# A change to a kernel

A Trainium2 kernel in Tile. Each change is traced through the code before it is run; then its result is given, and at the end why.

## The inputs

From the reference program:

~~~python
D_MODEL = 1024
BATCH = 1
SEQ = 256
DEPTH = 2
N_A_LAYERS = DEPTH // 2
N_B_LAYERS = DEPTH - N_A_LAYERS
CONV_WIDTH = 3
FFN_HIDDEN = -(-8 * D_MODEL // (3 * 256)) * 256
N_HEADS = 16
N_KV_GROUPS = 4
HEADS_PER_GROUP = N_HEADS // N_KV_GROUPS
HEAD_DIM = 64
L_CMP = 32
D_CMP = 16
L_SLC = 64
N_SEL = 16
WINDOW = 512
CMP_HIDDEN = 256
Q_BLOCK = 64
N_KV_SETS = 6
RMS_EPS = 1e-5
NEG_INF = -1e30
FORCE_BONUS = 1e4
DEPTH_2 = 1
ATTN_WIDTH = D_MODEL // 2
ATTN_HEAD_DIM = 64
N_ATTN_HEADS = ATTN_WIDTH // ATTN_HEAD_DIM
MLSTM_WIDTH = D_MODEL - ATTN_WIDTH
N_MLSTM_HEADS = 4
MLSTM_HEAD_DIM = MLSTM_WIDTH // N_MLSTM_HEADS
MLSTM_CHUNK = 64
CONV_WIDTH_2 = 4
DILATED_PATTERNS = ((128, 1), (512, 4), (2048, 16))
ATTN_BLOCK = 128
ATTN_SCALE = ATTN_HEAD_DIM ** -0.5
D_FF = ((8 * D_MODEL // 3 + 255) // 256) * 256
N_MOD = 6
RMS_EPS_2 = 1e-6
IN_COLS = sum(IN_SPLITS)
_drawn_inputs = setup_inputs
def setup_inputs(seed=0):
    out = dict(first_inputs(seed))
    for name, value in second_inputs(seed + 1).items():
        if name != "x":
            out[name + "_2"] = value
    return out
def setup_inputs(seed=0):
    import zlib
    import numpy as np
    out = dict(_drawn_inputs(seed))
    spreads = {}
    factors = {'kv_norm': 7.14,
     'cmp_pe_k': 8.0,
     'cmp_pe_v': 8.0,
     'b_norm': 8.0,
     'f_norm': 2.959,
     'g_mix_2': 4.337,
     'b_conv_2': 64.0,
     'b_igate_2': 200.0,
     'q_norm_g_2': 8.0,
     'k_norm_g_2': 8.0,
     'mlstm_norm_g_2': 19.65,
     'g_ffn_2': 4.078}
    for name, (base, spread) in spreads.items():
        noise = np.random.default_rng([zlib.crc32(name.encode()), seed]).standard_normal(out[name].shape)
        drawn = base * np.exp(spread * noise) if base else spread * noise
        out[name] = __import__('jax').numpy.asarray(drawn.astype(out[name].dtype))
    for name, factor in factors.items():
        out[name] = (out[name] * factor).astype(out[name].dtype)
    return out
~~~

## The kernel

This version passes the check below.

~~~python
import math
from contextlib import ExitStack
import numpy as np
import concourse.bass as bass
import concourse.tile as tile
from concourse import mybir
from concourse._compat import with_exitstack
F32 = mybir.dt.float32
F32R = mybir.dt.float32r
AF = mybir.ActivationFunctionType
OP = mybir.AluOpType
AX = mybir.AxisListType
T, D, F = 256, 1024, 2816
NJ = F // 256
NEG = -1.0e30
SLOPES = [2.0 ** (-8.0 * (h + 1) / 16.0) for h in range(16)]
CFG = dict(raw=4, hl=10, xt=4, s4=6, s2=13, s1=10, mm=2, acc=4, tp=2, cmph=1, q01=2, q21=6, lag1=2, lag2=3,
           ada0=5, adas=1, mch=(6, 3, 4, 7, 5), ach=(0, 1, 2), mlag=(0, 1, 2), alag=(0, 1, 2), dnx=3, mpos=0,
           ptd=0, wch=(4, 5, 6, 7, 0, 1, 2, 3), pab=(6, 3), kvp=1, qp=1, cmpo=(0, 1))
def _pieces():
    p = [("a_in", c, h) for c in (2, 4, 3, 5, 0, 1) for h in range(2)]
    p += [("a_out", c, h) for c in range(2) for h in range(2)]
    for j in range(NJ):
        p += [("gu0", j, h) for h in range(2)] + [("dn0", j, 0)]
    p += [("kv", c, h) for c in range(3) for h in range(2)]
    p += [("w1k", 0, h) for h in range(2)] + [("w1v", 0, h) for h in range(2)]
    p += [("qg", c, h) for c in range(3) for h in range(2)]
    p += [("wo", c, h) for c in range(2) for h in range(2)]
    for j in range(NJ):
        p += [("gu1", j, h) for h in range(2)] + [("dn1", j, 0)]
    p += [("ada", c, h) for c in range(12) for h in range(2)]
    p += [("w_in", c, h) for c in range(8) for h in range(2)]
    p += [("w_out", c, h) for c in range(2) for h in range(2)]
    for j in range(NJ):
        p += [("gu2", j, h) for h in range(2)] + [("dn2", j, 0)]
    return {k: i for i, k in enumerate(p)}
PIECES = _pieces()
WIDTH = {("qg", 1): 304, ("qg", 2): 256, ("w_in", 6): 264, ("w_in", 7): 256}
Q_ORDER = [4 * (2 * (c // 4) + s) + c % 4 for c in range(8) for s in range(2)]
_COLS = [("a_norm", 8), ("f_norm0", 8), ("kv_norm", 8), ("b_norm", 8), ("f_norm1", 8), ("g_mix", 8),
         ("g_ffn", 8), ("a_conv", 24), ("w_conv", 32), ("b_conv", 8), ("mlstm_g", 4), ("q_g", 1),
         ("k_g", 1), ("cT", 8), ("pe_k", 16), ("pe_v", 16), ("b_if", 8)]
COL = {}
_o = 0
for _n, _w in _COLS:
    COL[_n] = slice(_o, _o + _w)
    _o += _w
NCOL = _o
_TABS = [("ident", 128), ("ones", 128), ("R", 256), ("lnc", 256), ("mask", 256), ("triu", 256),
         ("Rc", 32), ("slope", 16), ("qscale", 8)]
TAB = {}
_o = 0
for _n, _w in _TABS:
    TAB[_n] = slice(_o, _o + _w)
    _o += _w
NTAB = _o
def _tables():
    t = np.zeros((128, NTAB), np.float32)
    q = np.arange(128)[:, None]
    k = np.arange(256)[None, :]
    t[:, TAB["ident"]] = np.eye(128)
    t[:, TAB["ones"]] = 1.0
    dist = q + 128 - k
    t[:, TAB["R"]] = np.where(dist >= 0, -dist, NEG)
    c = ((dist >= 0) & (dist <= 128)) * 1.0 + ((dist >= 0) & (dist % 4 == 0)) + ((dist >= 0) & (dist % 16 == 0))
    t[:, TAB["lnc"]] = np.where(c > 0, np.log(np.maximum(c, 1.0)), NEG)
    t[:, TAB["mask"]] = np.where(k >= q, 0.0, NEG)
    t[:, TAB["triu"]] = (k >= q) * 1.0
    rc = np.full((128, 2, 16), NEG)
    n = np.arange(15)[None, :]
    for b in range(2):
        tt = q + 128 * b
        rc[:, b, :15] = np.where(16 * n + 31 <= tt, 16 * n + 15.5 - tt, NEG)
    t[:, TAB["Rc"]] = rc.reshape(128, 32)
    t[:, TAB["slope"]] = np.array([SLOPES[h] for h in Q_ORDER])[None, :]
    for cc in range(8):
        for s in range(2):
            t[s * 64:(s + 1) * 64, TAB["qscale"].start + cc] = 0.125 / SLOPES[Q_ORDER[2 * cc + s]]
    return t
class Net:
    def __init__(self, ctx, tc, wall, cols, tabs, w2, rows, x, out, stop=99, cfg=None):
        self.tc, self.nc = tc, tc.nc
        self.wall, self.rows, self.xin, self.out, self.stop = wall, rows, x, out, stop
        cfg = dict(CFG, **(cfg or {}))
        nc = self.nc
        e = ctx.enter_context
        self.cn = e(tc.tile_pool(name="cn", bufs=1))
        self.wp = e(tc.tile_pool(name="wp", bufs=1))
        self.ac = e(tc.tile_pool(name="ac", bufs=1))
        self.ps = e(tc.tile_pool(name="ps", bufs=1, space=bass.MemoryType.PSUM))
        self.cfg = cfg
        self.cache, self.rawc = {}, {}
        self.x = [self.cn.tile([128, D], F32, name=f"x{b}") for b in range(2)]
        self.ident = self.cn.tile([128, 128], F32, name="ident")
        nc.scalar.dma_start(self.ident, tabs[:, :128])
        self.cols = self.cn.tile([128, NCOL], F32, name="cols")
        nc.scalar.dma_start(self.cols, cols)
        for b in range(2):
            for h in range(2):
                nc.sync.dma_start(self.x[b][:, h * 512:(h + 1) * 512],
                                  x[b * 128:(b + 1) * 128, h * 512:(h + 1) * 512])
            if b == 0:
                self.raw(("a_in", 2, 0), 0)
                self.raw(("a_in", 2, 0), 1)
        self.tabs = self.cn.tile([128, NTAB - 128], F32, name="tabs")
        self.tabs_in = tabs
        self.w2_in = w2
        self.mhalf = self.cn.tile([128, 8], F32, name="mhalf")
        nc.gpsimd.memset(self.mhalf, -0.5)
    def tab(self, n):
        s = TAB[n]
        return self.tabs[:, s.start - 128:s.stop - 128]
    def col(self, n, i=None, m=1):
        s = COL[n]
        return self.cols[:, s] if i is None else self.cols[:, s.start + i:s.start + i + m]
    def s4(self, name, shape=None, dt=F32):
        return self.ac.tile([128, 1056] if shape is None else shape, dt, name=name, tag="s4", bufs=self.cfg["s4"])
    def s2(self, name, shape=None, dt=F32):
        return self.ac.tile([128, 512] if shape is None else shape, dt, name=name, tag="s2", bufs=self.cfg["s2"])
    def s1(self, name, shape=None, dt=F32):
        return self.ac.tile([128, 256] if shape is None else shape, dt, name=name, tag="s1", bufs=self.cfg["s1"])
    def sm(self, name, w, bufs=4):
        return self.ac.tile([128, w], F32, name=name, tag=f"sm_{name}", bufs=bufs)
    def xt(self, name):
        return self.ac.tile([128, 8, 128], F32R, name=name, tag="xt", bufs=self.cfg["xt"])
    def pm(self, shape=None):
        return self.ps.tile(shape or [128, 512], F32, name="pm", tag="pm", bufs=self.cfg["mm"])
    def pa(self, shape=None):
        return self.ps.tile(shape or [128, 512], F32, name="pa", tag="pa", bufs=self.cfg["acc"])
    def pt(self, shape=None):
        return self.ps.tile(shape or [128, 4, 128], F32, name="pt", tag="pt", bufs=self.cfg["tp"])
    def raw(self, key, sub):
        k = key + (sub,)
        if k not in self.rawc:
            n = 2 * WIDTH.get(key[:2], 512)
            t = self.wp.tile([128, n], F32, name="raw", tag="raw", bufs=self.cfg["raw"])
            self.nc.sync.dma_start(t, self.wall[PIECES[key]][:, sub * n:(sub + 1) * n])
            self.rawc[k] = t
        return self.rawc[k]
    def split(self, hi, lo, src):
        return self.nc.scalar.copy(hi, src), self.nc.vector.tensor_sub(lo, src, hi.bitcast(F32))
    def w(self, key, sub):
        k = key + (sub,)
        if k not in self.cache:
            n = 2 * WIDTH.get(key[:2], 512)
            r = self.raw(key, sub)
            if key[0] in ("dn0", "dn1") and 2 * NJ - 4 <= 2 * key[1] + sub < 2 * NJ - 4 + self.cfg["dnx"]:
                hi, lo = self.s4("hi4", [128, n], F32R), self.s4("lo4", [128, n], F32R)
            else:
                hi = self.wp.tile([128, n], F32R, name="hi", tag="hi", bufs=self.cfg["hl"])
                lo = self.wp.tile([128, n], F32R, name="lo", tag="lo", bufs=self.cfg["hl"])
            gain = {"kv": "kv_norm", "qg": "b_norm"}.get(key[0])
            if gain is None:
                self.split(hi, lo, r)
            else:
                for i in range(2):
                    s = slice(i * n // 2, (i + 1) * n // 2)
                    g = self.col(gain, 4 * key[2] + 2 * sub + i)
                    self.nc.scalar.activation(hi[:, s], r[:, s], AF.Copy, scale=g)
                    self.nc.vector.scalar_tensor_tensor(lo[:, s], r[:, s], g, hi[:, s].bitcast(F32), op0=OP.mult,
                                                        op1=OP.subtract)
            self.cache[k] = (hi, lo)
        return self.cache[k]
    def mm3(self, ps, xh, xl, wh, wl, start, stop):
        mm = self.nc.tensor.matmul
        mm(ps, xh, wh, start=start, stop=False)
        mm(ps, xh, wl, start=False, stop=False)
        mm(ps, xl, wh, start=False, stop=stop)
    def proj(self, ps, x, wname, c, kts=range(8), ends=(0, 7)):
        xh, xl = x
        n = WIDTH.get((wname, c), 512)
        for kt in kts:
            hi, lo = self.w((wname, c, kt // 4), (kt % 4) // 2)
            o = (kt % 2) * n
            self.mm3(ps, xh[:, kt, :], xl[:, kt, :], hi[:, o:o + n], lo[:, o:o + n], kt == ends[0], kt == ends[1])
    def pipeline(self, items, stages, lags, hooks={}):
        for i in range(len(items) + lags[-1]):
            if i in hooks:
                hooks[i]()
            for f, lag in zip(stages, lags):
                if 0 <= i - lag < len(items):
                    f(*items[i - lag])
    def rstd_of(self, parts, eps):
        nc = self.nc
        t = self.sm("ms", 1)
        nc.vector.tensor_scalar(t, parts[:, 0:1], parts[:, 1:2], eps, op0=OP.add, op1=OP.add)
        r = self.sm("rstd", 1, bufs=8)
        nc.gpsimd.tensor_tensor(r, t, self.mhalf[:, 0:1], op=OP.pow)
        return r
    def squares(self, b, parts, h):
        j = self.s2("sqj")
        self.nc.scalar.activation(j, self.x[b][:, h * 512:(h + 1) * 512], AF.Square, scale=1.0 / 32.0,
                                  accum_out=parts[:, h:h + 1])
    def transposed(self, src4, evac):
        p = self.pt()
        for i, s in enumerate(src4):
            self.nc.tensor.transpose(p[:, i, :], s, self.ident)
        return evac(p)
    def xT_half(self, b, h, dst, gain=None, src=None, affine=None):
        nc = self.nc
        src = self.x[b] if src is None else src
        p = self.pt()
        for i in range(4):
            k = h * 4 + i
            o = (i if src is not self.x[b] else k) * 128
            nc.tensor.transpose(p[:, i, :], src[:, o:o + 128], self.ident)
        hl = [d[:, h * 4:h * 4 + 4, :] for d in dst]
        if gain is None and affine is None:
            return self.split(*hl, p)
        t = self.s2("xg", [128, 4, 128])
        if affine is None:
            nc.vector.tensor_mul(t, p, gain[:, h * 4:h * 4 + 4].unsqueeze(2).to_broadcast([128, 4, 128]))
        else:
            for i in range(4):
                k = h * 4 + i
                if i % 2:
                    nc.scalar.activation(t[:, i, :], p[:, i, :], AF.Identity, scale=affine[0][:, k:k + 1],
                                         bias=affine[1][:, k:k + 1])
                else:
                    nc.vector.tensor_scalar(t[:, i, :], p[:, i, :], affine[0][:, k:k + 1], affine[1][:, k:k + 1],
                                            op0=OP.mult, op1=OP.add)
        return self.split(*hl, t)
    def norm(self, gain, eps, post=None):
        X, R, parts = {}, {}, {}
        def after(b, h, bank):
            if h == 0:
                X[b] = self.xt("xh"), self.xt("xl")
                parts[b] = self.sm("parts", 2)
            xs = self.x[b][:, h * 512:(h + 1) * 512]
            if bank is not None:
                self.nc.vector.tensor_add(xs, xs, bank)
            self.xT_half(b, h, X[b], gain)
            self.squares(b, parts[b], h)
            if h == 1:
                r = self.rstd_of(parts[b], eps)
                R[b] = post(r) if post else r
        return after, X, R
    def norm_mod(self, aff, eps, gate=None, fin=None):
        nc = self.nc
        X, parts, later = {}, {}, []
        def after(b, h, bank):
            if h == 0:
                parts[b] = self.sm("parts4", 4)
            hs = slice(h * 512, (h + 1) * 512)
            xs = self.x[b][:, hs]
            if gate is None:
                nc.vector.tensor_add(xs, xs, bank)
            else:
                t = self.s2("gy")
                nc.vector.tensor_mul(t, bank, gate[:, hs])
                nc.vector.tensor_add(xs, xs, t)
            self.squares(b, parts[b][:, :2], h)
            if fin is not None:
                nc.vector.tensor_mul(xs, xs, fin[h])
                self.squares(b, parts[b][:, 2:], h)
            if h == 0:
                return
            if fin is None:
                rr = self.rstd_of(parts[b], eps)
            else:
                t, u = self.sm("ms", 1), self.sm("ms", 1)
                nc.vector.tensor_scalar(t, parts[b][:, 0:1], parts[b][:, 1:2], eps, op0=OP.add, op1=OP.add)
                nc.vector.scalar_tensor_tensor(u, t, 1.0e-6, parts[b][:, 2:3], op0=OP.mult, op1=OP.add)
                nc.vector.tensor_add(u, u, parts[b][:, 3:4])
                rr, r = self.sm("rstd", 1, bufs=8), self.sm("rstd", 1, bufs=8)
                nc.gpsimd.tensor_tensor(rr, u, self.mhalf[:, 0:1], op=OP.pow)
                nc.gpsimd.tensor_tensor(r, t, self.mhalf[:, 0:1], op=OP.pow)
            X[b] = self.xt("xh"), self.xt("xl")
            for k in range(2):
                ks = slice(k * 512, (k + 1) * 512)
                xn = self.s2("xn")
                nc.vector.tensor_scalar(xn, self.x[b][:, ks], rr, None, op0=OP.mult)
                self.marks = self.xT_half(b, k, X[b], src=xn, affine=aff)
            if fin is not None:
                later.append((b, r))
        def finish():
            for b, r in later:
                nc.vector.tensor_scalar(self.x[b], self.x[b], r, None, op0=OP.mult)
        return after, X, finish
    def ffn(self, layer, x, rs, after, between=None):
        nc = self.nc
        acc = [[self.pa() for _ in range(2)] for _ in range(2)]
        hts = {}
        def gu(b, j):
            p = self.pm()
            self.proj(p, x[b], f"gu{layer}", j)
            sg, h = self.s1("sg"), self.s1("hh")
            if rs is None:
                nc.scalar.activation(sg, p[:, :256], AF.Silu)
                nc.vector.tensor_mul(h, sg, p[:, 256:])
            else:
                nc.scalar.activation(sg, p[:, :256], AF.Silu, scale=rs[b])
                nc.vector.scalar_tensor_tensor(h, sg, rs[b], p[:, 256:], op0=OP.mult, op1=OP.mult)
            q = self.pt([128, 2, 128])
            for i in range(2):
                nc.tensor.transpose(q[:, i, :], h[:, i * 128:(i + 1) * 128], self.ident)
            hh, hl = self.s1("hth", [128, 2, 128], F32R), self.s1("htl", [128, 2, 128], F32R)
            self.split(hh, hl, q)
            hts[b, j] = (hh, hl)
        def dn(b, j):
            hh, hl = hts.pop((b, j))
            last = j == NJ - 1
            for n, i in ((0, 0), (0, 1), (1, 0), (1, 1)) if last else ((0, 0), (1, 0), (0, 1), (1, 1)):
                hi, lo = self.w((f"dn{layer}", j, 0), i)
                self.mm3(acc[b][n], hh[:, i, :], hl[:, i, :], hi[:, n * 512:(n + 1) * 512],
                         lo[:, n * 512:(n + 1) * 512], j == 0 and i == 0, last and i == 1)
                if last and i == 1:
                    after(b, n, acc[b][n])
        for j in range(NJ):
            gu(0, j)
            if j:
                dn(0, j - 1)
            if j == NJ - 1:
                dn(0, j)
            gu(1, j)
            if j:
                dn(1, j - 1)
            if between:
                between(j)
        dn(1, NJ - 1)
    def mixer_a(self, after):
        nc = self.nc
        def post(r):
            r2 = self.sm("r2", 1)
            nc.vector.tensor_mul(r2, r, r)
            return r, r2
        first, X, RS = self.norm(self.col("a_norm"), 1e-5, post)
        for b in range(2):
            for h in range(2):
                first(b, h, None)
        nc.scalar.dma_start(self.tabs, self.tabs_in[:, 128:])
        cvT = [self.s4(f"cvT{h}", [128, 4, 258]) for h in range(2)]
        for h in range(2):
            nc.gpsimd.memset(cvT[h][:, :, 0:2], 0.0)
        csb = {}
        Y = [(self.xt("yh"), self.xt("yl")) for b in range(2)]
        us = {}
        def conv(b, h):
            u = self.s2("u", [128, 4, 128])
            for i in range(4):
                k = h * 4 + i
                s = 128 * b
                nc.vector.tensor_scalar(u[:, i, :], cvT[h][:, i, s:s + 128], self.col("a_conv", k), None, op0=OP.mult)
                for j in (1, 2):
                    nc.vector.scalar_tensor_tensor(u[:, i, :], cvT[h][:, i, s + j:s + j + 128],
                                                   self.col("a_conv", 8 * j + k), u[:, i, :], op0=OP.mult, op1=OP.add)
            us[b, h] = u
        for c in (2, 4, 3, 5, 0, 1):
            for b in range(2):
                p = self.pm() if b else self.pa()
                self.proj(p, X[b], "a_in", c)
                h = c % 2
                if c in (2, 3):
                    t = self.s2("csb")
                    nc.scalar.activation(t, p, AF.Copy, scale=RS[b][1])
                    csb[b] = t
                elif c in (4, 5):
                    cv = self.s2("cv")
                    nc.vector.tensor_mul(cv, p, csb[b])
                    q = self.pt()
                    for i in range(4):
                        nc.tensor.transpose(q[:, i, :], cv[:, i * 128:(i + 1) * 128], self.ident)
                    nc.scalar.copy(cvT[h][:, :, 2 + 128 * b:130 + 128 * b], q)
                    conv(b, h)
                else:
                    t = self.s2("bsb")
                    nc.scalar.activation(t, p, AF.Copy, scale=RS[b][0])
                    q = self.pt()
                    for i in range(4):
                        nc.tensor.transpose(q[:, i, :], t[:, i * 128:(i + 1) * 128], self.ident)
                    y = self.s2("y", [128, 4, 128])
                    nc.vector.tensor_mul(y, q, us[b, h])
                    self.split(Y[b][0][:, h * 4:h * 4 + 4, :], Y[b][1][:, h * 4:h * 4 + 4, :], y)
        self.outproj(Y, "a_out", after)
    def outproj(self, Y, name, after):
        for c in range(2):
            for b in range(2):
                p = self.pa()
                self.proj(p, Y[b], name, c)
                after(b, c, p)
    def nsa(self, X, R, after):
        nc, cf = self.nc, self.cfg
        tp, cp = nc.tensor.transpose, nc.scalar.copy
        XD = [self.s4("xd", [128, 4, 240]) for _ in range(2)]
        KT = self.s4("kT", [128, 2, 2, 256])
        V = [self.s2("v", [128, 2, 256]) for _ in range(2)]
        QT = {}
        w2 = self.s2("w2", [128, 2, 2, 128])
        nc.scalar.dma_start(w2, self.w2_in)
        for c in range(3):
            for b in range(2):
                p = self.pm() if b or not cf["kvp"] else self.pa()
                self.proj(p, X[b], "kv", c)
                if c == 0:
                    for s in range(2):
                        t = self.s2("dup", [128, 4, 2, 64])
                        nc.scalar.activation(t, p[:, s * 256:(s + 1) * 256].rearrange("p (g d) -> p g d", g=4)
                                             .unsqueeze(2).to_broadcast([128, 4, 2, 64]), AF.Copy, scale=R[b])
                        q = self.pt()
                        for g in range(4):
                            tp(q[:, g, :], t[:, g].rearrange("p a d -> p (a d)"), self.ident)
                        pe = self.col("pe_k" if s == 0 else "pe_v")
                        for half in range(2):
                            hs = slice(half * 64, half * 64 + 64)
                            lo = max(0, 128 * b - 16 * half)
                            hi = min(240, 128 * b + 128 - 16 * half)
                            o = lo - (128 * b - 16 * half)
                            m = (hi - lo) // 16
                            nc.vector.tensor_add(
                                XD[s][hs, :, lo:hi].rearrange("p g (n l) -> p g n l", l=16),
                                q[hs, :, o:o + hi - lo].rearrange("p g (n l) -> p g n l", l=16),
                                pe[hs].unsqueeze(1).unsqueeze(1).to_broadcast([64, 4, m, 16]))
                else:
                    i = c - 1
                    t = self.s2("ksb", [128, 256])
                    nc.scalar.activation(t, p[:, :256], AF.Copy, scale=R[b])
                    nc.vector.tensor_scalar(V[b][:, i, :], p[:, 256:], R[b], None, op0=OP.mult)
                    q = self.pt([128, 2, 128])
                    for g in range(2):
                        tp(q[:, g, :], t[:, g * 128:(g + 1) * 128], self.ident)
                    cp(KT[:, :, i, b * 128:(b + 1) * 128], q)
        KC = self.sm("kc", 64, bufs=1)
        VC = self.s2("vc", [128, 2, 2, 128])
        nc.gpsimd.memset(KC, 0.0)
        nc.gpsimd.memset(VC, 0.0)
        def compress(s):
            xh, xl = self.s4("xdh", [128, 960], F32R), self.s4("xdl", [128, 960], F32R)
            self.split(xh, xl, XD[s].rearrange("p g t -> p (g t)"))
            hp = self.pm([128, 256])
            for l in range(16):
                hi, lo = self.w(("w1k" if s == 0 else "w1v", 0, l // 8), (l % 8) // 4)
                o = (l % 4) * 256
                self.mm3(hp[:60, :], xh[:, l::16], xl[:, l::16], hi[:, o:o + 256], lo[:, o:o + 256], l == 0, l == 15)
            th, hid = self.s1("cth"), self.s1("chid")
            nc.scalar.activation(th[:60, :], hp[:60, :], AF.Tanh, scale=0.5)
            nc.vector.tensor_scalar(th[:60, :], th[:60, :], 0.5, 0.5, op0=OP.mult, op1=OP.add)
            nc.vector.tensor_mul(hid[:60, :], th[:60, :], hp[:60, :])
            q = self.pt([128, 2, 60])
            for hh in range(2):
                tp(q[:, hh, :], hid[:60, hh * 128:(hh + 1) * 128], self.ident[:60, :60])
            h3 = self.sm("hidT", 120, bufs=2).rearrange("p (a c) -> p a c", a=2)
            cp(h3, q)
            if s == 0:
                kp = self.pm([128, 60])
                for hh in range(2):
                    nc.tensor.matmul(kp, w2[:, 0, hh, :], h3[:, hh, :], start=hh == 0, stop=hh == 1)
                for k in range(2):
                    ks = slice(k * 64, (k + 1) * 64)
                    nc.vector.tensor_copy(KC[ks].rearrange("p (a s n) -> p a s n", a=2, s=2)[:, :, k, :15],
                                          kp[ks].rearrange("p (a s n) -> p a s n", a=2, s=2)[:, :, k])
            else:
                vr = self.s2("vr", [128, 2, 2, 2, 2, 32])
                nc.gpsimd.memset(vr, 0.0)
                for hh in range(2):
                    nc.vector.tensor_copy(vr[:, hh, :, :, :, :15],
                                          h3[:, hh].rearrange("p (a s n) -> p a s n", a=2, s=2).unsqueeze(2)
                                          .to_broadcast([128, 2, 2, 2, 15]))
                vp = self.pm([128, 2, 64])
                for a in range(2):
                    for hh in range(2):
                        nc.tensor.matmul(vp[:, a, :], vr[:, hh, a].rearrange("p c s n -> p (c s n)"),
                                         w2[:, 1, hh, :64], start=hh == 0, stop=hh == 1)
                for c2 in range(2):
                    for k in range(2):
                        ps = slice(c2 * 64 + k * 32, c2 * 64 + k * 32 + 32)
                        nc.vector.tensor_copy(VC[ps, :, c2, k * 64:(k + 1) * 64], vp[ps])
        GE = {}
        def query(c, b):
            if c == 1:
                QT[b] = self.s4("qT", [128, 8, 128])
            p = self.pm() if b or not cf["qp"] else self.pa()
            self.proj(p[:, :WIDTH.get(("qg", c), 512)], X[b], "qg", c)
            if c == 1:
                nr = self.sm("nr", 1)
                nc.vector.tensor_scalar(nr, R[b], -1.0, None, op0=OP.mult)
                e = self.sm("ge", 48, bufs=2)
                nc.scalar.activation(e, p[:, 256:304], AF.Exp, scale=nr)
                nc.vector.tensor_scalar(e, e, 1.0, None, op0=OP.add)
                GE[b] = e.rearrange("p (h c) -> p h c", c=3)
            n, k = (4, 0) if c == 0 else (2, 2 + 2 * c)
            t = self.s2("qsb")
            nc.scalar.activation(t[:, :n * 128], p[:, :n * 128], AF.Copy, scale=R[b])
            q = self.pt()
            for i in range(n):
                tp(q[:, i, :], t[:, i * 128:(i + 1) * 128], self.ident)
            nc.vector.tensor_mul(QT[b][:, k:k + n, :], q[:, :n], self.tab("qscale")[:, k:k + n]
                                 .unsqueeze(2).to_broadcast([128, n, 128]))
        query(1, 0)
        compress(0)
        query(1, 1)
        query(0, 0)
        compress(1)
        query(2, 0)
        Y, PCT = {}, {}
        def cmp_branch(b):
            sp = self.pa([128, 8, 2, 16])
            for c in range(8):
                nc.tensor.matmul(sp[:, c], QT[b][:, c, :], KC[:, (c // 4) * 32:(c // 4) * 32 + 32],
                                 start=True, stop=True)
            sc = self.s1("sc", [128, 16, 15])
            Rc = self.tab("Rc").rearrange("p (b n) -> p b n", b=2)[:, b, :15]
            nc.vector.tensor_add(sc, sp.rearrange("p c s n -> p (c s) n")[:, :, :15],
                                 Rc.unsqueeze(1).to_broadcast([128, 16, 15]))
            nc.vector.tensor_mul(sc, sc, self.tab("slope").unsqueeze(2).to_broadcast([128, 16, 15]))
            mx = self.sm("cmx", 16)
            nc.vector.tensor_reduce(mx, sc, AX.X, OP.max)
            nc.vector.tensor_scalar(mx, mx, -1.0e20, None, op0=OP.max)
            nc.vector.tensor_sub(sc, sc, mx.unsqueeze(2).to_broadcast([128, 16, 15]))
            nc.scalar.activation(sc, sc, AF.Exp)
            sw = self.sm("csw", 16)
            nc.vector.tensor_reduce(sw, sc, AX.X, OP.add)
            nc.vector.tensor_scalar(sw, sw, 1.0e-30, None, op0=OP.max)
            nc.vector.tensor_mul(sw, sw, GE[b][:, :, 0])
            nc.vector.reciprocal(sw, sw)
            pc = self.s2("pc", [128, 4, 4, 32])
            nc.gpsimd.memset(pc, 0.0)
            nc.vector.tensor_mul(pc.rearrange("p g i n -> p (g i) n")[:, :, :15], sc,
                                 sw.unsqueeze(2).to_broadcast([128, 16, 15]))
            q = self.pt()
            for g in range(4):
                tp(q[:, g, :], pc[:, g].rearrange("p i n -> p (i n)"), self.ident)
            PCT[b] = self.s2("pcT", [128, 4, 128])
            cp(PCT[b], q)
        for b in range(2):
            nk = 128 * (b + 1)
            Y[b] = (self.xt("oh"), self.xt("ol"))
            ops, st = {}, {}
            def scores(c, s, b=b, nk=nk):
                h = 4 * (2 * (c // 4) + s) + c % 4
                hs = slice(s * 64, s * 64 + 64)
                sp = self.pa([128, 2, nk])
                nc.tensor.matmul(sp, QT[b][hs, c, :], KT[hs, c // 4, :, :nk], start=True, stop=True)
                P = self.s2("P", [128, 2, nk])
                nm, sums = self.sm("nm", 2), self.sm("sums", 2)
                Rt = self.tab("R")[:, 256 - nk:]
                for r in range(2):
                    nc.vector.tensor_tensor_reduce(P[:, r, :], sp[:, r, :], Rt, -SLOPES[h], 3.0e38, OP.add,
                                                   OP.min, nm[:, r:r + 1])
                    nc.scalar.activation(P[:, r, :], P[:, r, :], AF.Exp, bias=nm[:, r:r + 1], scale=-1.0,
                                         accum_out=sums[:, r:r + 1])
                nc.vector.tensor_mul(sums, sums, GE[b][:, 2 * c + s, 1:3])
                nc.vector.reciprocal(sums, sums)
                for r in range(2):
                    nc.vector.tensor_scalar(P[:, r, :], P[:, r, :], sums[:, r:r + 1], None, op0=OP.mult)
                st[c, s] = P
            def turn(c, s, b=b):
                P, nb = st[c, s], b + 1
                q = self.pt([128, 2, nb, 128])
                for r in range(2):
                    for k in range(nb):
                        tp(q[:, r, k, :], P[:, r, k * 128:(k + 1) * 128], self.ident)
                PT = self.s2("PT", [128, 2, nb, 128])
                cp(PT, q)
                st[c, s] = PT
            def values(c, s, b=b):
                g, i, nb, PT = 2 * (c // 4) + s, c % 4, b + 1, st.pop((c, s))
                if c % 4 == 0 and s == 0:
                    ops[0] = self.pm([128, 4, 128])
                o = ops[0][s * 64:s * 64 + 64, i, :]
                for r in range(2):
                    for k in range(nb):
                        nc.tensor.matmul(o, V[k][:, r, g * 64:(g + 1) * 64], PT[:, r, k, :],
                                         start=r == 0 and k == 0, stop=False, skip_group_check=True)
                if s == 1:
                    nc.tensor.matmul(ops[0][:, i, :], VC[:, c // 4, c % 2, :], PCT[b][:, c // 2, :], start=False,
                                     stop=True, skip_group_check=True)
                if i == 3 and s == 1:
                    cs = slice(c - 3, c + 1)
                    self.split(Y[b][0][:, cs, :], Y[b][1][:, cs, :], ops[0])
            hooks = {cf["cmph"]: lambda b=b: cmp_branch(b)}
            if b == 0:
                hooks[cf["q01"]] = lambda: query(0, 1)
                hooks[cf["q21"]] = lambda: query(2, 1)
            self.pipeline([(c, s) for c in range(8) for s in range(2)], (scores, turn, values),
                          (0, cf["lag1"], cf["lag2"]), hooks)
        self.outproj(Y, "wo", after)
    def ada_setup(self):
        nc = self.nc
        t = self.sm("cs0", 8, bufs=1)
        self.cs = self.sm("cs", 8, bufs=1)
        nc.scalar.activation(t, self.col("cT"), AF.Tanh, scale=0.5)
        nc.vector.tensor_scalar(t, t, 0.5, 0.5, op0=OP.mult, op1=OP.add)
        nc.vector.tensor_mul(self.cs, t, self.col("cT"))
        self.mod = self.sm("mod", 48, bufs=1)
        self.gt = [self.cn.tile([128, D], F32, name=f"gt{i}") for i in range(2)]
    def ada(self, n):
        nc = self.nc
        acc = self.s2("ada")
        nc.gpsimd.memset(acc, 0.0)
        nc.scalar.dma_start(acc[0:1, :], self.rows[0:1, D + n * 512:D + (n + 1) * 512])
        for k in range(8):
            r = self.raw(("ada", n, k // 4), (k % 4) // 2)
            nc.vector.scalar_tensor_tensor(acc, r[:, (k % 2) * 512:(k % 2) * 512 + 512], self.cs[:, k:k + 1], acc,
                                           op0=OP.mult, op1=OP.add)
        part, h = divmod(n, 2)
        p = self.pt([128, 512])
        if part in (2, 5):
            nc.tensor.matmul(p, self.tab("ones"), acc, start=True, stop=True)
            nc.scalar.copy(self.gt[part // 3][:, h * 512:(h + 1) * 512], p)
        else:
            for j in range(4):
                nc.tensor.matmul(p[:, j:j + 1], acc[:, j * 128:(j + 1) * 128], self.tab("ones")[:, 0:1],
                                 start=True, stop=True)
            nc.vector.tensor_copy(self.mod[:, n * 4:n * 4 + 4], p[:, :4])
    def affine(self, shift, scale, gain):
        g = self.sm("G", 8, bufs=2)
        self.nc.vector.tensor_scalar(g, self.mod[:, scale * 8:scale * 8 + 8], 1.0, None, op0=OP.add)
        self.nc.vector.tensor_mul(g, g, gain)
        return g, self.mod[:, shift * 8:shift * 8 + 8]
    def mixer_b(self, X, after, finish):
        nc = self.nc
        tp, cp, mm = nc.tensor.transpose, nc.scalar.copy, nc.tensor.matmul
        V = nc.vector
        marks = self.marks
        gi, sp = {}, {}
        def gates(b, p):
            gi[b] = self.sm("gi", 8, bufs=2)
            V.tensor_add(gi[b], p, self.col("b_if"))
        def softplus(b):
            f = gi[b][:, 4:8]
            e, u, d, l = (self.sm(n, 4, bufs=2) for n in ("ge_", "gu_", "gd_", "gl_"))
            V.scalar_tensor_tensor(d, f, -1.0, f, op0=OP.mult, op1=OP.max)
            nc.scalar.activation(e, d, AF.Exp, scale=-1.0)
            V.tensor_scalar(u, e, 1.0, None, op0=OP.add)
            nc.scalar.activation(l, u, AF.Ln)
            V.tensor_scalar(d, u, -1.0, None, op0=OP.add)
            V.tensor_sub(d, e, d)
            V.reciprocal(u, u)
            V.tensor_mul(d, d, u)
            V.tensor_add(l, l, d)
            V.tensor_scalar(d, f, -1.0, 0.0, op0=OP.mult, op1=OP.max)
            sp[b] = self.sm("sp", 4, bufs=2)
            V.tensor_add(sp[b], l, d)
        nM, ac, eG = self.s1("nM"), self.sm("acol", 8, bufs=1), self.sm("eG", 8, bufs=1)
        def gate_rows():
            triu = self.tab("triu")
            rp = self.pa([128, 2, 256])
            for kind in range(2):
                for b in range(2):
                    o = rp[0:4, kind, b * 128:(b + 1) * 128]
                    if kind == 0:
                        mm(o, gi[b][:, 0:4], self.ident, start=True, stop=False)
                    for k in range(b + 1):
                        mm(o, sp[k], triu[:, (b - k) * 128:(b - k) * 128 + 128], start=kind == 1 and k == 0, stop=k == b)
            bufs = [self.s2(f"scan{i}") for i in range(3)]
            for t in bufs:
                nc.gpsimd.memset(t[0:4, 0:128], 0.0)
            V.tensor_copy(bufs[0][0:4, 128:384], rp[0:4, 0, :])
            src = 0
            for i in range(8):
                d = 1 << i
                dst = 1 + i % 2
                V.tensor_max(bufs[dst][0:4, 128:384], bufs[src][0:4, 128:384], bufs[src][0:4, 128 - d:384 - d])
                src = dst
            M = bufs[src][0:4, 128:384]
            G = self.s1("G")
            V.tensor_scalar(nM[0:4, :], M, -1.0, None, op0=OP.mult)
            V.tensor_add(G[0:4, :], rp[0:4, 1, :], nM[0:4, :])
            q = self.pt([128, 2, 2, 4])
            for b in range(2):
                tp(q[:, 0, b, :], bufs[0][0:4, 128 + b * 128:256 + b * 128], self.ident[0:4, 0:4])
                tp(q[:, 1, b, :], G[0:4, b * 128:(b + 1) * 128], self.ident[0:4, 0:4])
            V.tensor_copy(ac, q[:, 0].rearrange("p a b -> p (a b)"))
            nc.scalar.activation(eG, q[:, 1].rearrange("p a b -> p (a b)"), AF.Exp)
        CI = [self.s4(f"ci{i}", [128, 4, 259]) for i in range(2)]
        QK = [self.s4(f"qk{i}", [128, 4, 256]) for i in range(2)]
        QA, KA = self.s4("qa", [128, 4, 256]), self.s4("ka", [128, 4, 256])
        for i in range(2):
            nc.gpsimd.memset(CI[i][:, :, 0:3], 0.0)
        qgs = self.sm("qgs", 1, bufs=1)
        V.tensor_scalar(qgs, self.col("q_g"), 0.125, None, op0=OP.mult)
        VA, VM, OG = {}, {}, {}
        Y = [(self.xt("zh"), self.xt("zl")) for b in range(2)]
        def conv(b, i):
            u = self.s2("cu", [128, 4, 128])
            s = 128 * b
            for k in range(4):
                f = 4 * i + k
                V.tensor_scalar(u[:, k, :], CI[i][:, k, s:s + 128], self.col("w_conv", f), self.col("b_conv", f),
                                op0=OP.mult, op1=OP.add)
                for j in (1, 2, 3):
                    V.scalar_tensor_tensor(u[:, k, :], CI[i][:, k, s + j:s + j + 128], self.col("w_conv", 8 * j + f),
                                           u[:, k, :], op0=OP.mult, op1=OP.add)
            nc.scalar.activation(QK[i][:, :, s:s + 128], u, AF.Silu)
        ml = {}
        def heads(b, pr):
            nb = b + 1
            tb = slice(b * 128, (b + 1) * 128)
            for hh in range(2):
                h = 2 * pr + hh
                ss = self.pa([128, 2, 2, 128])
                for k in range(nb):
                    mm(ss[:, 0, k, :], QK[1][:, h, k * 128:(k + 1) * 128], QK[0][:, h, tb], start=True, stop=True)
                mm(ss[:, 1, 0, :], self.ident[0:4, h:h + 1].to_broadcast([4, 128]), nM[0:4, tb], start=True, stop=True)
                Dt = self.s1("Dt", [128, 2, 128])
                V.tensor_add(Dt[:, b, :], ss[:, 1, 0, :], self.tab("mask")[:, :128])
                if b:
                    nc.scalar.activation(Dt[:, 0, :], ss[:, 1, 0, :], AF.Exp, bias=ac[:, h:h + 1])
                nc.scalar.activation(Dt[:, b, :], Dt[:, b, :], AF.Exp, bias=ac[:, 4 * b + h:4 * b + h + 1])
                SD = self.s1("SD", [128, 2, 128])
                V.scalar_tensor_tensor(SD[:, :nb], ss[:, 0, :nb], 128 ** -0.5, Dt[:, :nb], op0=OP.mult,
                                       op1=OP.mult)
                ml[b, h] = SD
        def mix(b, pr):
            nb = b + 1
            ph = self.pa([128, 2, 130])
            ml[b, pr, "ph"] = ph
            for hh in range(2):
                h = 2 * pr + hh
                for k in range(nb):
                    mm(ph[:, hh, :129], ml[b, h][:, k, :], VM[k][:, h, :129], start=k == 0, stop=k == nb - 1)
            den, s2 = self.sm("den", 2), self.sm("ssq", 2)
            V.tensor_scalar(s2, ph[:, :, 128], -1.0, None, op0=OP.mult)
            V.tensor_max(den, ph[:, :, 128], s2)
            V.tensor_max(den, den, eG[:, 4 * b + 2 * pr:4 * b + 2 * pr + 2])
            V.reciprocal(den, den)
            for hh in range(2):
                j = self.s1("sqh", [128, 128])
                nc.scalar.activation(j, ph[:, hh, :128], AF.Square, scale=den[:, hh:hh + 1],
                                     accum_out=s2[:, hh:hh + 1])
            V.tensor_scalar(s2, s2, 1.0 / 128.0, 1.0e-6, op0=OP.mult, op1=OP.add)
            rr = self.sm("rr", 2)
            nc.gpsimd.tensor_tensor(rr, s2, self.mhalf[:, 0:2], op=OP.pow)
            V.scalar_tensor_tensor(rr, rr, 0.5, den, op0=OP.mult, op1=OP.mult)
            hm = self.s1("hm", [128, 2, 128])
            for hh in range(2):
                h = 2 * pr + hh
                V.scalar_tensor_tensor(hm[:, hh, :], ph[:, hh, :128], rr[:, hh:hh + 1],
                                       OG[b][:, h * 128:(h + 1) * 128], op0=OP.mult, op1=OP.mult)
            ml[b, pr] = hm
        def turn_m(b, pr):
            q = self.pt([128, 2, 128])
            for hh in range(2):
                tp(q[:, hh, :], ml[b, pr][:, hh, :], self.ident)
            ht = self.s1("hmT", [128, 2, 128])
            V.tensor_mul(ht, q, self.col("mlstm_g")[:, 2 * pr:2 * pr + 2].unsqueeze(2).to_broadcast([128, 2, 128]))
            fs = slice(4 + 2 * pr, 6 + 2 * pr)
            self.split(Y[b][0][:, fs, :], Y[b][1][:, fs, :], ht)
        def attend(b):
            nk, nb = 128 * (b + 1), b + 1
            st, ops = {}, {}
            def scores(c):
                sps = [self.pa([128, nk]) for _ in range(2)]
                P = self.s2("P", [128, 2, nk])
                nm, sums = self.sm("nm", 2), self.sm("sums", 2)
                for s in range(2):
                    hs = slice(s * 64, s * 64 + 64)
                    mm(sps[s], QA[hs, c, b * 128:(b + 1) * 128], KA[hs, c, :nk], start=True, stop=True)
                for s in range(2):
                    V.tensor_tensor_reduce(P[:, s, :], sps[s], self.tab("lnc")[:, 256 - nk:], -1.0, 3.0e38,
                                           OP.add, OP.min, nm[:, s:s + 1])
                    nc.scalar.activation(P[:, s, :], P[:, s, :], AF.Exp, bias=nm[:, s:s + 1], scale=-1.0,
                                         accum_out=sums[:, s:s + 1])
                V.reciprocal(sums, sums)
                for s in range(2):
                    V.tensor_scalar(P[:, s, :], P[:, s, :], sums[:, s:s + 1], None, op0=OP.mult)
                st[c] = P
            def turn(c):
                q = self.pt([128, 2, nb, 128])
                for s in range(2):
                    for k in range(nb):
                        tp(q[:, s, k, :], st[c][:, s, k * 128:(k + 1) * 128], self.ident)
                st[c] = self.s2("PT", [128, 2, nb, 128])
                cp(st[c], q)
            def values(c):
                if c == 0:
                    ops[0] = self.pm([128, 4, 128])
                for s in range(2):
                    h = 2 * c + s
                    for k in range(nb):
                        mm(ops[0][s * 64:s * 64 + 64, c, :], VA[k][:, h * 64:(h + 1) * 64], st[c][:, s, k, :],
                           start=k == 0, stop=k == nb - 1)
                if c == 3:
                    self.split(Y[b][0][:, :4, :], Y[b][1][:, :4, :], ops[0])
            self.pipeline([(c,) for c in range(4)], (scores, turn, values), self.cfg["alag"])
        def chunk(c):
            for b in range(2):
                p = self.pa() if b == 0 and c in self.cfg["pab"] else self.pm()
                self.proj(p[:, :WIDTH.get(("w_in", c), 512)], X[b], "w_in", c)
                tb = slice(b * 128, (b + 1) * 128)
                if c in (3, 4):
                    t = self.s2("cin")
                    cp(t, p)
                    q = self.pt()
                    for i in range(4):
                        tp(q[:, i, :], t[:, i * 128:(i + 1) * 128], self.ident)
                    cp(CI[c - 3][:, :, 3 + b * 128:131 + b * 128], q)
                    conv(b, c - 3)
                elif c == 5:
                    VM[b] = self.s2("vm", [128, 4, 130])
                    nc.gpsimd.memset(VM[b][:, :, 128:130], 1.0)
                    cp(VM[b][:, :, :128], p.rearrange("p (h d) -> p h d", h=4))
                elif c in (0, 1):
                    sq = self.s2("qsq")
                    nc.scalar.activation(sq, p, AF.Square, scale=0.125)
                    ss = self.sm("qss", 8)
                    V.tensor_reduce(ss, sq.rearrange("p (h d) -> p h d", h=8), AX.X, OP.add)
                    V.tensor_scalar(ss, ss, 1.0e-6, None, op0=OP.add)
                    r = self.sm("qr", 8)
                    nc.gpsimd.tensor_tensor(r, ss, self.mhalf, op=OP.pow)
                    t = self.s2("qn")
                    V.tensor_mul(t.rearrange("p (h d) -> p h d", h=8), p.rearrange("p (h d) -> p h d", h=8),
                                 r.unsqueeze(2).to_broadcast([128, 8, 64]))
                    q = self.pt()
                    for i in range(4):
                        tp(q[:, i, :], t[:, i * 128:(i + 1) * 128], self.ident)
                    nc.scalar.activation((QA if c == 0 else KA)[:, :, tb], q, AF.Copy,
                                         scale=qgs if c == 0 else self.col("k_g"))
                elif c == 2:
                    VA[b] = self.s2("va")
                    cp(VA[b], p)
                else:
                    if c == 6:
                        gates(b, p[:, 256:264])
                        OG[b] = self.s2("og")
                    o = OG[b][:, (c - 6) * 256:(c - 5) * 256]
                    nc.scalar.activation(o, p[:, :256], AF.Tanh, scale=0.5)
                    V.tensor_scalar(o, o, 1.0, None, op0=OP.add)
        mch, ach = self.cfg["mch"], self.cfg["ach"]
        for c in mch[:-1]:
            chunk(c)
        with self.tc.issue_after(marks[0].ins), self.tc.issue_after(marks[1].ins):
            for b in range(2):
                softplus(b)
            gate_rows()
            finish()
        chunk(mch[-1])
        for c in ach[:self.cfg["mpos"]]:
            chunk(c)
        self.pipeline([(b, pr) for b in range(2) for pr in range(2)], (heads, mix, turn_m), self.cfg["mlag"])
        for c in ach[self.cfg["mpos"]:]:
            chunk(c)
        for b in range(2):
            attend(b)
        for c in range(2):
            for b in range(2):
                p = self.pa()
                self.proj(p, Y[b], "w_out", c, kts=(4, 5, 6, 7, 0, 1, 2, 3), ends=(4, 3))
                after(b, c, p)
@with_exitstack
def kernel_body(ctx, tc, wall, cols, tabs, w2, rows, x, out, stop=99, cfg=None):
    nc = tc.nc
    n = Net(ctx, tc, wall, cols, tabs, w2, rows, x, out, stop, cfg)
    def dump():
        for b in range(2):
            nc.sync.dma_start(out[b * 128:(b + 1) * 128, :], n.x[b])
    after, X, RS = n.norm(n.col("f_norm0"), 1e-5)
    n.mixer_a(after)
    if stop == 1:
        return dump()
    n.ada_setup()
    after, X1, R1 = n.norm(None, 1e-5)
    a0, st = n.cfg["ada0"], n.cfg["adas"]
    first = {min(NJ - 1, st + i * (NJ - 1) // a0): i for i in range(a0)} if a0 else {}
    assert len(first) == a0
    n.ffn(0, X, RS, after, between=lambda j: n.ada(first[j]) if j in first else None)
    if stop == 2:
        return dump()
    after, X, RS = n.norm(n.col("f_norm1"), 1e-5)
    n.nsa(X1, R1, after)
    if stop == 3:
        return dump()
    fin = [n.s2(f"fin{h}") for h in range(2)]
    for h in range(2):
        nc.scalar.dma_start(fin[h], bass.AP(tensor=rows.tensor, offset=rows.offset + h * 512, ap=[[0, 128], [1, 512]]))
    hook = {}
    after, X1, finish = n.norm_mod(hook, 1e-5, fin=fin)
    def between(j):
        if a0 + j < 12:
            n.ada(a0 + j)
        if a0 + j == 12:
            hook[0], hook[1] = n.affine(0, 1, n.col("g_mix"))
    n.ffn(1, X, RS, after, between)
    if stop in (4, 5):
        finish()
        return dump()
    aff = n.affine(3, 4, n.col("g_ffn"))
    after, X, _ = n.norm_mod(aff, 1e-6, gate=n.gt[0])
    n.mixer_b(X1, after, finish)
    if stop == 6:
        return dump()
    def last(b, h, bank):
        hs = slice(h * 512, (h + 1) * 512)
        t = n.s2("gy")
        nc.vector.tensor_mul(t, bank, n.gt[1][:, hs])
        nc.vector.tensor_add(t, t, n.x[b][:, hs])
        nc.sync.dma_start(out[b * 128:(b + 1) * 128, hs], t)
    n.ffn(2, X, None, last)
def _proj(w, cols):
    w = w[:, cols]
    n = w.shape[1]
    out = np.zeros((2, 128, 2048), np.float32)
    out[:, :, :4 * n] = w.reshape(2, 4, 128, n).transpose(0, 2, 1, 3).reshape(2, 128, 4 * n)
    return out
def _gu(wg, wu, j):
    s = slice(j * 256, (j + 1) * 256)
    w = np.concatenate([wg[:, s], wu[:, s]], axis=1)
    return w.reshape(2, 4, 128, 512).transpose(0, 2, 1, 3).reshape(2, 128, 2048)
def _down(w, j):
    return w[j * 256:(j + 1) * 256].reshape(2, 128, 1024).transpose(1, 0, 2).reshape(128, 2048)
def _w1(w):
    return w.reshape(2, 16, 64, 256).transpose(0, 2, 1, 3).reshape(128, 2, 2048).transpose(1, 0, 2)
def _layout(i):
    i = {k: np.asarray(v) for k, v in i.items()}
    wall = np.empty((len(PIECES), 128, 2048), np.float32)
    qg = i["b_w_qg"][0]
    qcols = np.concatenate([np.arange(h * 64, (h + 1) * 64) for h in Q_ORDER])
    src = {"a_in": i["a_w_in"][0], "a_out": i["a_w_out"][0], "kv": i["w_kv"], "qg": qg,
           "wo": i["b_w_o"][0][qcols], "ada": i["w_ada_2"][0], "w_in": i["w_in_2"][0], "w_out": i["w_out_2"][0]}
    gcols = np.concatenate([1024 + 3 * h + np.arange(3) for h in Q_ORDER])
    special = {("qg", 0): qcols[:512], ("qg", 1): np.concatenate([qcols[512:768], gcols]), ("qg", 2): qcols[768:],
               ("w_in", 6): np.concatenate([np.arange(3072, 3328), np.arange(3584, 3592)]),
               ("w_in", 7): np.arange(3328, 3584)}
    gu = {0: (i["f_w_gu"][0][:, :F], i["f_w_gu"][0][:, F:], i["f_w_down"][0]),
          1: (i["f_w_gu"][1][:, :F], i["f_w_gu"][1][:, F:], i["f_w_down"][1]),
          2: (i["w_gate_2"][0], i["w_up_2"][0], i["w_down_2"][0])}
    for (n, c, h), at in PIECES.items():
        if h:
            continue
        if n in src:
            wall[at:at + 2] = _proj(src[n], special.get((n, c), slice(c * 512, (c + 1) * 512)))
        elif n.startswith("gu"):
            wall[at:at + 2] = _gu(gu[int(n[2])][0], gu[int(n[2])][1], c)
        elif n.startswith("dn"):
            wall[at] = _down(gu[int(n[2])][2], c)
        else:
            wall[at:at + 2] = _w1(i["cmp_" + n[:2] + "_" + n[2]])
    def fm(v):
        return v.reshape(-1, 128).T
    cols = np.zeros((128, NCOL), np.float32)
    def pe(v):
        return v.reshape(2, 16, 64).transpose(0, 2, 1).reshape(128, 16)
    vals = {"a_norm": fm(i["a_norm"][0]), "f_norm0": fm(i["f_norm"][0]), "kv_norm": fm(i["kv_norm"]),
            "b_norm": fm(i["b_norm"][0]), "f_norm1": fm(i["f_norm"][1]), "g_mix": fm(i["g_mix_2"][0]),
            "g_ffn": fm(i["g_ffn_2"][0]), "a_conv": fm(i["a_conv"][0]), "w_conv": fm(i["w_conv_2"][0]),
            "b_conv": fm(i["b_conv_2"][0]), "mlstm_g": fm(i["mlstm_norm_g_2"][0]),
            "q_g": np.tile(i["q_norm_g_2"][0], 2)[:, None], "k_g": np.tile(i["k_norm_g_2"][0], 2)[:, None],
            "cT": fm(i["c_2"][0]), "pe_k": pe(i["cmp_pe_k"]), "pe_v": pe(i["cmp_pe_v"]),
            "b_if": np.tile(np.concatenate([i["b_igate_2"][0], i["b_fgate_2"][0]])[None], (128, 1))}
    for n, v in vals.items():
        cols[:, COL[n]] = v
    w2 = np.stack([np.concatenate([i["cmp_w2_k"]] * 2, axis=1), np.concatenate([i["cmp_w2_v"]] * 2, axis=1)])
    w2 = np.ascontiguousarray(w2.reshape(2, 2, 128, 128).transpose(2, 0, 1, 3))
    rows = np.concatenate([i["final_norm"], i["b_ada_2"][0]])[None]
    return {"wall": wall, "cols": cols, "tabs": _tables(), "w2": w2,
            "rows": np.ascontiguousarray(rows), "x": np.ascontiguousarray(i["x"][0])}
def kernel(**inputs):
    import concourse.bacc as _bacc
    from concourse.bass_utils import run_bass_kernel_spmd as _run
    nc = _bacc.Bacc("TRN2", target_bir_lowering=False, num_devices=1)
    arrays, args = {}, []
    for name, a in _layout(inputs).items():
        arrays[f"in_{name}_dram"] = a
        args.append(nc.dram_tensor(f"in_{name}_dram", a.shape, mybir.dt.from_np(a.dtype), kind="ExternalInput").ap())
    args.append(nc.dram_tensor("out_0_dram", (T, D), F32, kind="ExternalOutput").ap())
    with tile.TileContext(nc) as tc:
        kernel_body(tc, *args)
    r = _run(nc, [arrays], core_ids=[0])
    return r.results[0]["out_0_dram"].reshape(1, T, D)
~~~

## The check

Each version is built for the chip and then run in the instruction-level simulator with its race detector on. The run must end, and the outputs must be finite and agree with the reference within bounds. A version can fail by a data race, a semaphore race, a deadlock, NaN or inf, wrong values, a read of memory that it has not written, or a refusal by the build. The simulator fills memory that was never written with NaN and refuses most reads of bytes that still belong to an earlier tile. Tile gives a tile its slot at its first write; tiles of one tag take their slots in the order in which the code first writes them, while other ready work may be reordered; a deadlock over slots is found when the kernel is built.

## Change 1, to the kernel above

~~~diff
--- before.py
+++ after.py
@@ -14,9 +14,9 @@
 NJ = F // 256
 NEG = -1.0e30
 SLOPES = [2.0 ** (-8.0 * (h + 1) / 16.0) for h in range(16)]
-CFG = dict(raw=4, hl=10, xt=4, s4=6, s2=13, s1=10, mm=2, acc=4, tp=2, cmph=1, q01=2, q21=6, lag1=2, lag2=3,
-           ada0=5, adas=1, mch=(6, 3, 4, 7, 5), ach=(0, 1, 2), mlag=(0, 1, 2), alag=(0, 1, 2), dnx=3, mpos=0,
-           ptd=0, wch=(4, 5, 6, 7, 0, 1, 2, 3), pab=(6, 3), kvp=1, qp=1, cmpo=(0, 1))
+CFG = dict(raw=5, hl=10, xt=4, s4=6, s2=14, s1=8, mm=2, acc=4, tp=2, cmph=1, q01=2, q21=4, lag1=2, lag2=4,
+           ada0=5, adas=1, mch=(6, 7, 3, 4, 5), ach=(0, 1, 2), mlag=(0, 1, 3), alag=(0, 2, 3), dnx=0, mpos=0,
+           pab=(6, 3, 7), kvp=1, qp=1)
 def _pieces():
     p = [("a_in", c, h) for c in (2, 4, 3, 5, 0, 1) for h in range(2)]
     p += [("a_out", c, h) for c in range(2) for h in range(2)]
@@ -569,6 +569,7 @@
                     self.split(Y[b][0][:, cs, :], Y[b][1][:, cs, :], ops[0])
             hooks = {cf["cmph"]: lambda b=b: cmp_branch(b)}
             if b == 0:
+                assert len({cf["cmph"], cf["q01"], cf["q21"]}) == 3
                 hooks[cf["q01"]] = lambda: query(0, 1)
                 hooks[cf["q21"]] = lambda: query(2, 1)
             self.pipeline([(c, s) for c in range(8) for s in range(2)], (scores, turn, values),
~~~

### Trace

1. Hunks, in order.
   - CFG sizes: `raw` 4→5, `s2` 13→14, `s1` 10→8.
   - CFG schedule: `q21` 6→4, `lag2` 3→4, `mch` to (6,7,3,4,5), `mlag` to (0,1,3), `alag` to (0,2,3), `dnx` 3→0. `pab` gains 7. Keys `ptd`, `wch`, `cmpo` go.
   - An assert that the three NSA hook indices differ.

2. Names. The code reads `cfg` for raw, hl, xt, s4, s2, s1, mm, acc, tp, cmph, q01, q21, lag1, lag2, kvp, qp, ada0, adas, dnx, pab, mch, ach, mpos, mlag, alag. None of the removed keys is looked up. The assert sees {1,2,4}, size 3.

3. Space per partition, in bytes.
   - cn: x 8192, ident 512, cols 704, tabs 4832, mhalf 32, gt 8192 = 22464.
   - raw 5·4096 = 20480; hi and lo 81920; s4 6·4224 = 25344.
   - s2: the largest tile is `vm`, 520 floats, so 14·2080 = 29120. s1 8192; xt 16384; small tags about 4704.
   - Sum 208608, against 208 KiB = 212992 in the Trainium skill's SBUF page. About 4.3 KB remains.

4. `dnx=0`: do the dn weights overrun `hl=10`? The range `18 <= 2*j+sub < 18` is empty, so all go to hi/lo. A middle j holds 4 gu and 2 dn. At j=10, `gu(0,10)` has 4, `dn(0,9)` 2, `dn(0,10)` 2: 8 of 10. s4 only loses users.

5. NSA, `q21=4`, `lag2=4`. At i=2, `query(0,1)`; at i=4, `query(2,1)` takes a pm and evacuates it before `values` item 0 takes `ops[0]`. Items 0–7 hold that pm until i=11, and item 8 takes the next at i=12. `qg` 0 and 2 hold 8 hi/lo tiles until the hooks. `cmp_branch(b)` at i=1 precedes the first PCT read, at i=5. QT[1] is complete before the b=1 pass.

6. NSA s2 peak in a middle trip: P for i, i-1, i-2 (3), PT for i-2, i-3, i-4 (3), V 2, VC 1, PCT 1 = 10 of 14. `Y[0]` is first written at i=11, after the last X read. The last trip, i=19, only drains.

7. FFN with `s1=8`: at `gu(0,j)` hth/htl of (0,j-1) and (1,j-1) make 4, plus sg and hh: 6. Writing the new hth/htl after the transposes gives 6 again. Fits.

8. mLSTM with `mlag=(0,1,3)`, `s1=8`.
   - i=0: nM, Dt, SD pair.
   - i=2: hm0 is live, giving at most 7.
   - i=3: hm0, hm1, SD of item 2 (2), SD h0, Dt h1, SD h1 = 7, plus nM, whose last read is the preceding matmul: at most 8.
   - `mix(2)` then adds one sqh to SD 4, hm 2: 7. `turn_m(0)` adds hmT to hm0–hm2 and SD 2: 6.
   - i=6 only turns item 3.

9. Do the shared `ml` keys clash under the longer lag? `mix(b,0)` reads ml[b,0], ml[b,1] and then replaces key 0; `mix(b,1)` replaces key 1 afterwards. `heads(b,1)` touches keys 2 and 3. `turn_m` finds its hm at either lag.

10. Step 8 assumed each hmT is freed at once. It is not: `Y` needs xt slots, all four held by X until chunks 0, 1, 2 have read it, and those are coded after the mLSTM. Four hmT can then be pinned in s1. Can the chunks advance regardless? Their projections use pm (`pab` lacks 0, 1, 2), while mLSTM uses pa and pt. They need s2, never s1: OG 2, VM 2, at most 4 qn, one qsq, VA 2 = 11 of 14. Even with pt stalled, `V.tensor_mul(t..., p...)` frees pm into qn, and chunk 2 needs no pt. X is thus released independently, Y gets slots, and hmT drains. The cycle never closes.

11. `mch`: `OG[b]` is created at c=6 and read at c=7; `gates` runs at c=6, before `softplus`. Chunk 5 still precedes `mix`, so VM exists. `marks` come from the preceding FFN, so the `issue_after` edges point backwards. Chunk 7's b=0 pa is freed by its Tanh read; `rp` needs one pa later.

12. `alag=(0,2,3)`: P 3, PT 2, VA 2 = 7 of s2. `turn(c)` transposes P before rebinding `st[c]`. Scores use two pa. `ops[0]` is taken at i=3 and split at i=6.

13. Elsewhere, mixer_a's pinned `y` tiles (4) and `u` (4) fit with bsb in 14. Every raw tile is read by its split at once, so 5 is harmless. No arithmetic changes.

14. Weighing: the riskiest spot is s1 at 8 under pinned hmT tiles, closed by chunks 0–2 running through pm and s2 alone. Space is the second doubt, with some 4 KB spare. The forecast is a pass.

Verdict before the run: it passes the check (chance of passing: 85 in 100).

### Result

The version passed the check.

## Why change 1 passed

A near version read memory that it had not written, or went out of bounds:

~~~text
RuntimeError: Attempt to read data for sbuf tensor qT_3041 (id: 582) accessed memory that's potentially conflicting with
  - xd_2559 (line 117, id: 497)
~~~

From that version to this one:

~~~diff
--- before.py
+++ after.py
@@ -15,6 +15,6 @@
 NEG = -1.0e30
 SLOPES = [2.0 ** (-8.0 * (h + 1) / 16.0) for h in range(16)]
-CFG = dict(raw=5, hl=10, xt=4, s4=6, s2=14, s1=10, mm=2, acc=4, tp=2, cmph=1, q01=4, q21=4, lag1=2, lag2=3,
-           ada0=4, adas=1, mch=(6, 7, 3, 4, 5), ach=(0, 1, 2), mlag=(0, 1, 3), alag=(0, 2, 3), dnx=1, mpos=0,
+CFG = dict(raw=5, hl=10, xt=4, s4=6, s2=14, s1=8, mm=2, acc=4, tp=2, cmph=1, q01=2, q21=4, lag1=2, lag2=4,
+           ada0=5, adas=1, mch=(6, 7, 3, 4, 5), ach=(0, 1, 2), mlag=(0, 1, 3), alag=(0, 2, 3), dnx=0, mpos=0,
            pab=(6, 3, 7), kvp=1, qp=1)
 def _pieces():
@@ -570,4 +570,5 @@
             hooks = {cf["cmph"]: lambda b=b: cmp_branch(b)}
             if b == 0:
+                assert len({cf["cmph"], cf["q01"], cf["q21"]}) == 3
                 hooks[cf["q01"]] = lambda: query(0, 1)
                 hooks[cf["q21"]] = lambda: query(2, 1)
~~~

The easiest place to break is the hook table in `nsa`. `hooks` is a dict keyed by pipeline index, so two equal keys keep only the later lambda.

Here the keys are `cmph`=1, `q01`=2 and `q21`=4. All three hooks run, and the new `assert len({cf["cmph"], cf["q01"], cf["q21"]}) == 3` would stop a collision at build. That rule comes from the code.

The near version had `q01=4, q21=4`. There `hooks[cf["q21"]]` replaced `hooks[cf["q01"]]`, so `query(0, 1)` was never emitted. It is the only writer of chunks 0 to 3 of `QT[1]`. `query(1, 1)` and `query(2, 1)` write `QT[b][:, k:k + n, :]` with k=4 and k=6, n=2. In the b=1 pass, `QT[b][hs, c, :]` and `cmp_branch` read from c=0, bytes that still belonged to an `xd` tile of the same `s4` tag. The message names exactly `qT` against `xd`. Which of the two readers tripped first is not printed.

In this version `query(0, 1)` runs at i=2 and `query(2, 1)` at i=4 of the b=0 pass, so all eight chunks of `QT[1]` are written before the b=1 pass. The starting kernel was protected by `q01=2, q21=6`.

On a chip. No chip run of this version is shown, and a pass in the simulator leaves that open.

The trace in hindsight. The forecast was right. Step 2 noted the set {1,2,4}, and step 5 placed both queries and closed "QT[1] is complete before the b=1 pass". Neither said that equal keys drop a query, and step 14 named `s1` as the riskiest spot.

Step 3, "s4 6·4224": every `s4` call passes a shape. The largest is `ci`, 4·259=1036 floats, 4144 bytes, padded to 4160. Six make 24960, so the sum is 208224, leaving about 4,600 bytes.

Step 13, "Every raw tile is read by its split at once": `ada` reads raw tiles with `scalar_tensor_tensor`, and `kv` and `qg` weights go through `activation` with a gain.

The pass settles the doubts on space and on `s1=8` with pinned hmT tiles, for this build.

To carry over. When a change moves schedule indices used as dict keys, check that they stay distinct, because a collision silently drops a producer. Then confirm that every slice of the tile it fills still has a writer before the first read.
